# A change to a kernel

A Trainium2 kernel in Tile. Each change is traced through the code before it is run; then its result is given, and at the end why.

## The inputs

From the reference program:

~~~python
D_MODEL = 1024
BATCH = 1
SEQ = 1024
DEPTH = 2
GRID_W = 64
CTX_LEN = 256
N_MIXERS = 2
RET_HEADS = 4
RET_QK_DIM = D_MODEL // RET_HEADS
RET_V_DIM = 2 * D_MODEL // RET_HEADS
RET_CHUNK = 128
DECAY_EXP_FWD = 5.0
DECAY_EXP_BWD = 5.5
ROPE_BASE = 10000.0
CONV_WIDTH = 3
FFN_HIDDEN = -(-8 * D_MODEL // (3 * 256)) * 256
N_RET_LAYERS = (DEPTH + N_MIXERS - 1) // N_MIXERS
N_CONV_LAYERS = DEPTH // N_MIXERS
EPS = 1e-6
kernel_name = "hybrid_retention_shortconv_dit"
_drawn_inputs = setup_inputs
def setup_inputs(seed: int = 0) -> dict:
    key = jax.random.key(seed)
    ks = jax.random.split(key, 20)
    D, F = D_MODEL, FFN_HIDDEN
    nrm = jax.random.normal
    f32 = jnp.float32
    return {
        "x": nrm(ks[0], (BATCH, SEQ, D), f32),
        "c": nrm(ks[1], (BATCH, D), f32),
        "ctx": nrm(ks[2], (BATCH, CTX_LEN, D), f32),
        "c_ctx": nrm(ks[3], (D,), f32),
        "ada_w": nrm(ks[4], (DEPTH, D, 6 * D), f32) * (0.5 * D ** -0.5),
        "ada_b": nrm(ks[5], (DEPTH, 6 * D), f32) * 0.02,
        "norm_mix": 1.0 + 0.02 * nrm(ks[6], (DEPTH, D), f32),
        "norm_ffn": 1.0 + 0.02 * nrm(ks[7], (DEPTH, D), f32),
        "ret_w_qkvg": nrm(ks[8], (N_RET_LAYERS, D, 6 * D), f32) * D ** -0.5,
        "ret_w_o": nrm(ks[9], (N_RET_LAYERS, 2 * D, D), f32) * (2 * D) ** -0.5,
        "conv_w_in": nrm(ks[10], (N_CONV_LAYERS, D, 3 * D), f32) * D ** -0.5,
        "conv_w": nrm(ks[11], (N_CONV_LAYERS, CONV_WIDTH, D), f32) * CONV_WIDTH ** -0.5,
        "conv_w_out": nrm(ks[12], (N_CONV_LAYERS, D, D), f32) * D ** -0.5,
        "ffn_w1": nrm(ks[13], (DEPTH, D, F), f32) * D ** -0.5,
        "ffn_w3": nrm(ks[14], (DEPTH, D, F), f32) * D ** -0.5,
        "ffn_w2": nrm(ks[15], (DEPTH, F, D), f32) * F ** -0.5,
        "final_norm": 1.0 + 0.02 * nrm(ks[16], (D,), f32),
    }
def setup_inputs(seed=0):
    import zlib
    import numpy as np
    out = dict(_drawn_inputs(seed))
    spreads = {}
    factors = {'norm_mix': 3.885, 'norm_ffn': 6.457, 'final_norm': 2.85}
    for name, (base, spread) in spreads.items():
        noise = np.random.default_rng([zlib.crc32(name.encode()), seed]).standard_normal(out[name].shape)
        drawn = base * np.exp(spread * noise) if base else spread * noise
        out[name] = __import__('jax').numpy.asarray(drawn.astype(out[name].dtype))
    for name, factor in factors.items():
        out[name] = (out[name] * factor).astype(out[name].dtype)
    return out
~~~

## The kernel

This version passes the check below. Parts that the changes do not touch are left out, as marked.

~~~python
from collections import deque
from contextlib import ExitStack
import numpy as np
import concourse.bass as bass
import concourse.tile as tile
from concourse import mybir
from concourse._compat import with_exitstack
from concourse.masks import make_identity
F32 = mybir.dt.float32
F32R = mybir.dt.float32r
I32 = mybir.dt.int32
AF = mybir.ActivationFunctionType
ALU = mybir.AluOpType
P = 128
D = 1024
T = 1024
CTX = 256
TB = 512
NTB = T // TB
KT = D // P
HEADS = 4
DK = 256
DV = 512
NCH = T // P
NCX = CTX // P
FH = 2816
FT = FH // P
EPS = 1e-6
R_O = ((0, 6), (6, 6), (12, 4))
R_F = ((0, 6), (6, 6), (12, 6), (18, 4))
R_C = ((0, 4), (4, 4))
C_ADAB = 0
C_NMIX = 96
C_NFFN = 112
C_FIN = 128
C_CONV = 136
N_COLS = 160
N_UNITS = 38
N_EXTRA = 6
N_TILES = 13
@with_exitstack
def hybrid_kernel(ctx: ExitStack, tc: tile.TileContext, a: dict):
    nc = tc.nc
    const = ctx.enter_context(tc.tile_pool(name="const", bufs=1))
    up = ctx.enter_context(tc.tile_pool(name="up", bufs=N_UNITS))
    tp = ctx.enter_context(tc.tile_pool(name="tp", bufs=N_TILES))
    sm = ctx.enter_context(tc.tile_pool(name="sm", bufs=4))
    dr = ctx.enter_context(tc.tile_pool(name="dr", bufs=1, space=bass.MemoryType.DRAM))
    pp = ctx.enter_context(
        tc.tile_pool(name="pp", bufs=8, space=bass.MemoryType.PSUM, reuse_waits="tile")
    )
    def unit():
        return up.tile([P, 2, 512], F32R, tag="u", name="u")
    def raw():
        return up.tile([P, 1024], F32, tag="u", name="raw")
    def ttile():
        return tp.tile([P, 512], F32, tag="t", name="tt")
    first_phase = ExitStack()
    extra = {"e": first_phase.enter_context(tc.tile_pool(name="ep", bufs=N_EXTRA))}
    def raw2():
        return extra["e"].tile([P, 1024], F32, tag="e", name="raw2")
    def next_phase():
        first_phase.close()
        extra["l"] = ctx.enter_context(tc.tile_pool(name="lp", bufs=2 * N_EXTRA))
    def ttile2():
        return extra["l"].tile([P, 512], F32, tag="l", name="t2")
    def bank():
        return pp.tile([P, 512], F32, tag="p", name="ps")
    cols = const.tile([P, N_COLS], F32, name="cols")
    nc.sync.dma_start(cols, a["cols"])
    cc = const.tile([P, KT, 2], F32, name="cc")
    nc.sync.dma_start(cc, a["cc"])
    sc = const.tile([P, KT, 2], F32, name="sc")
    nc.scalar.activation(sc, cc, AF.Silu)
    ident = const.tile([P, P], F32, name="ident")
    make_identity(nc, ident)
    ones = const.tile([P, P], F32, name="ones")
    nc.vector.memset(ones, 1.0)
    hooks = deque()
    def unit_done(n=1):
        for _ in range(n):
            if hooks:
                hooks.popleft()()
    def flush():
        while hooks:
            hooks.popleft()()
    def nothing():
        pass
    def split(dst_hi, dst_lo, src, eng=None):
        nc.scalar.copy(dst_hi, src)
        (eng or nc.vector).tensor_sub(dst_lo, src, dst_hi.bitcast(F32))
    def mm3(ps, w_hi, w_lo, x_hi, x_lo, first, last, group=True):
        kw = {} if group else {"skip_group_check": True}
        nc.tensor.matmul(ps, w_hi, x_lo, start=first, stop=False, **kw)
        nc.tensor.matmul(ps, w_lo, x_hi, start=False, stop=False, **kw)
        nc.tensor.matmul(ps, w_hi, x_hi, start=False, stop=last, **kw)
    def rsqrt(dst, v, n):
        s = sm.tile([P, 8], I32, tag="rs_i", name="rs_i")
        nc.vector.tensor_scalar(
            s[:, :n], v.bitcast(I32), 1, None, op0=ALU.logical_shift_right
        )
        nc.vector.tensor_scalar(
            dst.bitcast(I32), s[:, :n], -1, 1597463007, op0=ALU.mult, op1=ALU.add
        )
        for _ in range(3):
            u = sm.tile([P, 8], F32, tag="rs_u", name="rs_u")
            nc.vector.tensor_tensor(u[:, :n], dst, dst, op=ALU.mult)
            nc.vector.scalar_tensor_tensor(
                u[:, :n], u[:, :n], -0.5, v, op0=ALU.mult, op1=ALU.mult
            )
            nc.vector.scalar_tensor_tensor(
                dst, u[:, :n], 1.5, dst, op0=ALU.add, op1=ALU.mult
            )
    def to_scale(s, gain):
        nc.vector.scalar_tensor_tensor(s, s, 1.0, gain, op0=ALU.add, op1=ALU.mult)
    def ada_raw(i, b):
        out = []
        for half in range(2):
            r = raw()
            nc.sync.dma_start(r, a["ada_w"][i, b, :, half * 1024 : (half + 1) * 1024])
            out += [r[:, k * 256 : (k + 1) * 256] for k in range(4)]
        return out
    mods = {
        (i, n): const.tile([P, KT], F32, name=f"ada_{i}_{n}")
        for i, n in ((0, 2), (0, 4), (0, 3), (0, 5), (1, 1), (1, 0), (1, 2), (1, 4), (1, 3), (1, 5))
    }
    gains = {(0, 4): C_NFFN, (1, 1): C_NMIX + 8, (1, 4): C_NFFN + 8}
    todo = deque((i, n, b) for i, n in mods for b in range(4))
    def ada_next(until=None):
        if not todo or (until is not None and todo[0][:2] == until):
            return
        i, n, b = todo.popleft()
        r = ada_raw(i, n * 4 + b)
        sums = ttile()[:, :256]
        nc.vector.tensor_scalar(sums, r[0], sc[:, 0, 0:1], None, op0=ALU.mult)
        for kt in range(1, KT):
            nc.vector.scalar_tensor_tensor(
                sums, r[kt], sc[:, kt, 0:1], sums, op0=ALU.mult, op1=ALU.add
            )
        def over_partitions():
            ps = bank()
            for j in range(2):
                nc.tensor.matmul(
                    ps[:, j : j + 1], sums[:, j * P : (j + 1) * P], ones[:, 0:1],
                    start=True, stop=True,
                )
            o = C_ADAB + i * 48 + n * 8 + b * 2
            out = mods[i, n][:, b * 2 : b * 2 + 2]
            nc.vector.tensor_tensor(out, ps[:, :2], cols[:, o : o + 2], op=ALU.add)
            if (i, n) in gains:
                to_scale(out, cols[:, gains[i, n] + b * 2 : gains[i, n] + b * 2 + 2])
        hooks.extend([nothing, over_partitions])
    def ada_both(i, chunk, mid=nothing):
        cps = bank()
        for half in range(2):
            ps = bank()
            for e in range(2):
                r = ada_raw(i, chunk * 4 + half * 2 + e)
                for kt in range(KT):
                    nc.tensor.matmul(
                        ps[:2, e * 256 : (e + 1) * 256], sc[:, kt], r[kt],
                        start=kt == 0, stop=kt == KT - 1,
                    )
            row = ttile()
            nc.scalar.copy(row[:2], ps[:2])
            if half == 0:
                mid()
            for n in range(4):
                c = half * 4 + n
                nc.tensor.transpose(
                    cps[:, 2 * c : 2 * c + 2], row[:2, n * P : (n + 1) * P], ident[:2, :2]
                )
        out = const.tile([P, KT, 2], F32, name=f"adab_{i}_{chunk}")
        o = C_ADAB + i * 48 + chunk * 8
        nc.vector.tensor_tensor(
            out, cps[:, : 2 * KT].rearrange("p (k v) -> p k v", v=2),
            cols[:, o : o + 8].unsqueeze(2).to_broadcast([P, KT, 2]), op=ALU.add,
        )
        return out
    def sq_add(acc, h, first, n=512, eng=nc.vector):
        if first:
            nc.scalar.activation(acc[:, :n], h, AF.Square)
        else:
            s = ttile()
            nc.scalar.activation(s[:, :n], h, AF.Square)
            eng.tensor_tensor(acc[:, :n], acc[:, :n], s[:, :n], op=ALU.add)
    def rstd_diag(acc, n):
        nb = n // P
        ps = bank()
        for j in range(nb):
            nc.tensor.matmul(
                ps[:, j : j + 1], acc[:, j * P : (j + 1) * P], ones[:, 0:1],
                start=True, stop=True,
            )
        v = sm.tile([P, 8], F32, tag="rs_v", name="rs_v")
# ... lines 196 to 198 left out
        y = sm.tile([P, 8], F32, tag="rs_y", name="rs_y")
# ... lines 200 to 206 left out
    def spread(dg, n):
        rb = bank()
        nc.tensor.matmul(rb[:, :n], ones, dg[:, :n], start=True, stop=True)
        return rb
    def modulated(dst_hi, dst_lo, h, s, sh, rb, n, eng=None):
        nc.vector.scalar_tensor_tensor(
            h, h, s, rb[:, :n], op0=ALU.mult, op1=ALU.mult
        )
        if eng is None:
            nc.scalar.activation(dst_hi, h, AF.Identity, bias=sh)
            nc.vector.scalar_tensor_tensor(
                dst_lo, h, sh, dst_hi.bitcast(F32), op0=ALU.add, op1=ALU.subtract
            )
        else:
            nc.scalar.activation(h, h, AF.Identity, bias=sh)
            split(dst_hi, dst_lo, h, eng)
    def load_raw(src, nk, alloc=raw):
        out = []
        for j in range(2):
            r = alloc()
            nc.sync.dma_start(r[:, : nk * P], src[:, j * nk * P : (j + 1) * nk * P])
            out.append(r)
        return out
    def load_pair(src, nk, other=()):
        raws = load_raw(src, nk)
        out = {}
        u, used = None, 4
        for j in range(2):
            kt = 0
            while kt < nk:
                if used == 4:
                    u, used = unit(), 0
                n = min(4 - used, nk - kt)
                s = slice(used * P, (used + n) * P)
                split(
                    u[:, 0, s], u[:, 1, s], raws[j][:, kt * P : (kt + n) * P],
                    nc.gpsimd if len(out) // 4 in other else nc.vector,
                )
                for k in range(n):
                    c = slice((used + k) * P, (used + k + 1) * P)
                    out[kt + k, j] = (u[:, 0, c], u[:, 1, c])
                used += n
                kt += n
        return out
    def product(xs, w, nk, tb, j):
        ps = bank()
        for kt in range(nk):
            x = xs[kt, tb]
            mm3(ps, *w[kt, j], x[:, 0], x[:, 1], kt == 0, kt == nk - 1)
        return ps
    def linear(xs, nk, blocks, tokens_first=False, between=None):
        def one(w, tb, consume):
            for j in range(2):
                consume(j, tb, product(xs, w, nk, tb, j), False)
                unit_done()
        ws = {}
        def weights(n):
            if n < len(blocks) and n not in ws:
                src = blocks[n][0]
                ws[n] = src if isinstance(src, dict) else load_pair(src, nk)
        weights(0)
        if tokens_first:
            for tb in range(NTB):
                for n, (_, consume, *_) in enumerate(blocks):
                    weights(n + 1)
                    one(ws[n], tb, consume)
                if between is not None:
                    between(tb)
        else:
            for n, (_, consume, *_) in enumerate(blocks):
                weights(n + 1)
                for tb in range(NTB):
                    one(ws[n], tb, consume)
    def from_dram(xs, src, k0, n, tbs=range(NTB)):
        for tb in tbs:
            for k in range(n):
                if (k, tb) not in xs:
                    t = ttile()
                    nc.sync.dma_start(t, src(k0 + k, tb))
                    x = unit()
                    split(x[:, 0], x[:, 1], t)
                    xs[k, tb] = x
    S_X = {4: "21-11", 5: "22", 2: "11", 3: "12-22", 1: "11+22", 6: "11+12", 7: "21+22"}
    S_W = {4: "22", 5: "11+12", 2: "21+22", 3: "11", 1: "11+22", 6: "21-11", 7: "12-22"}
    S_ORDER = (4, 5, 2, 3, 1, 6, 7)
    S_AHEAD = 4
    def combined(parts, name, eng):
        if len(name) == 2:
            return parts[name]
        t = ttile()
        op = ALU.add if name[2] == "+" else ALU.subtract
        eng.tensor_tensor(t, parts[name[:2]], parts[name[3:]], op=op)
        return t
    def s_operand(xs, b, n, kt):
        name = S_X[n]
        parts = {f"{i + 1}{j + 1}": (kt + 4 * i, j) for i in range(2) for j in range(2)}
        if name in parts and parts[name] in xs:
            return xs[parts[name]]
        t = combined(
            {k: b[v] for k, v in parts.items()}, name, nc.gpsimd if kt % 2 else nc.vector
        )
        u = unit()
        split(u[:, 0], u[:, 1], t)
        return u
    def strassen(xc, blocks, tail=(), alloc=raw):
        seq = [(p, n) for p in range(len(blocks)) for n in S_ORDER]
        raws, ws = {}, {}
        def load(p):
            if p < len(blocks) and p not in raws:
                r = load_raw(blocks[p][0], KT, alloc)
                raws[p] = {
                    f"{j + 1}{i + 1}": r[j][:, i * 512 : (i + 1) * 512]
                    for i in range(2) for j in range(2)
                }
        def weight(i):
            if i < len(seq):
                p, n = seq[i]
                t = combined(raws[p], S_W[n], nc.vector)
                u = unit()
                split(u[:, 0], u[:, 1], t)
                ws[i] = u
        ahead = [lambda: load(0)] + [lambda i=i: weight(i) for i in range(S_AHEAD)]
        return ahead, lambda: strassen_products(xc, blocks, tail, seq, ws, load, weight)
    def strassen_products(xc, blocks, tail, seq, ws, load, weight):
        banks, m = {}, {}
        for i, (p, n) in enumerate(seq):
            consume = blocks[p][1]
            if n == S_ORDER[0]:
                load(p + 1)
                blocks[p][2]()
                if p == len(blocks) - 1:
                    hooks.extend(tail)
            weight(i + S_AHEAD)
            first = {4: "v", 5: "z", 1: "x", 6: "y"}.get(n)
            where = first or {2: "v", 3: "z", 7: "x"}[n]
            if first:
                banks[where] = bank()
            ps, w = banks[where], ws.pop(i)
            for kt in range(4):
                c = slice(kt * P, (kt + 1) * P)
                x = xc[n][kt]
                mm3(
                    ps, w[:, 0, c], w[:, 1, c], x[:, 0], x[:, 1],
                    first is not None and kt == 0, kt == 3, False,
                )
            if n in (4, 5, 1):
                m[n] = ttile()
                nc.scalar.copy(m[n], ps)
            if n == 2:
                consume(1, 0, ps, False)
            if n == 3:
                consume(0, 1, ps, False)
                nc.vector.tensor_sub(m[4], m[4], m[5])
                nc.vector.tensor_add(m[5], m[4], ps)
# ... lines 361 to 366 left out
            if n == 7:
                nc.vector.tensor_add(m[4], m[4], ps)
                consume(0, 0, m[4], True)
            unit_done()
    def spilled(name, *counts, shape=(P, 512)):
        if not counts:
            return dr.tile(list(shape), F32, name=name)
        return [spilled(f"{name}_{i}", *counts[1:], shape=shape) for i in range(counts[0])]
    q_d = spilled("q_d", HEADS, 2, NTB)
    k_d = spilled("k_d", HEADS, (NCH + NCX) // 2)
    v_d = spilled("v_d", HEADS, NCH + NCX)
    g_d = spilled("g_d", HEADS, NCH)
    s_d = spilled("s_d", HEADS, NTB)
    og_d = spilled("og_d", HEADS, NTB, shape=(P, 4, 512))
    u_d = spilled("u_d", FT, NTB)
    h_d = spilled("h_d", KT, NTB)
    def piece(src):
        out = []
        for e in range(2):
            r = raw2()
            nc.sync.dma_start(r, src[:, e * 1024 : (e + 1) * 1024])
            out += [r[:, :512], r[:, 512:]]
        return out
    def in_parts(src):
        u = unit()
        split(u[:, 0], u[:, 1], src)
        return u
# ... lines 394 to 398 left out
    for kt, h in enumerate(ch):
        sq_add(acc, h, kt == 0, CTX)
    box = {}
    s1 = ada_both(0, 1, lambda: box.update(dg=rstd_diag(acc, CTX)))
    to_scale(s1, cols[:, C_NMIX : C_NMIX + 8].unsqueeze(2).to_broadcast([P, KT, 2]))
    ctx_blocks = [a["w_kc"][0, j] for j in range(2)]
    ctx_blocks += [a["w_v"][h // 2, h % 2] for h in range(HEADS)]
    c_raws, c_ws = {}, {}
    def ctx_load(n):
        if n < 2 * len(ctx_blocks):
            c_raws[n] = piece(ctx_blocks[n // 2][n % 2])
    def ctx_weight(b, kt):
        if b < len(ctx_blocks):
            c_ws[b, kt] = in_parts(c_raws[2 * b + kt // 4][kt % 4])
    def middle():
        rb = spread(box["dg"], CTX)
        for kt, h in enumerate(ch):
            nc.vector.scalar_tensor_tensor(
                h, h, s1[:, kt, 1:2], rb[:, :CTX], op0=ALU.mult, op1=ALU.mult
            )
        ctx_load(0)
        ctx_load(1)
        for kt in range(4):
            ctx_weight(0, kt)
    sh1 = ada_both(0, 0, middle)
    ac = {}
    for kt, h in enumerate(ch):
# ... lines 426 to 435 left out
    xc = {n: {} for n in S_ORDER}
    def load_x(tb):
        for kt in range(KT):
            nc.sync.dma_start(xt[kt, tb], a["xT"][kt, tb])
    def x_hooks(tb):
        box = {}
        def sq(k2):
            if k2 == 0:
                box["acc"] = ttile()
            for kt in (2 * k2, 2 * k2 + 1):
                sq_add(box["acc"], xt[kt, tb], kt == 0, TB, nc.gpsimd)
        def diag():
            box["dg"] = rstd_diag(box["acc"], TB)
        def mod(k2):
            if k2 == 0:
                box["rb"] = spread(box["dg"], TB)
            for kt in (2 * k2, 2 * k2 + 1):
                h = xt[kt, tb]
                nc.vector.scalar_tensor_tensor(
                    h, h, s1[:, kt, 0:1], box["rb"], op0=ALU.mult, op1=ALU.mult
                )
                nc.scalar.activation(h, h, AF.Identity, bias=sh1[:, kt, 0:1])
        out = [lambda k2=k2: sq(k2) for k2 in range(4)] + [diag]
        return out + [lambda k2=k2: mod(k2) for k2 in range(4)]
    def x_operand(n, kt):
        xc[n][kt] = s_operand({}, xt, n, kt)
    def operand_hooks(n):
        return [lambda kt=kt: x_operand(n, kt) for kt in range(4)]
    kdec = const.tile([P, HEADS, NCH + NCX, 2], F32, name="kdec")
    nc.scalar.dma_start(kdec, a["kdec"])
    odec = const.tile([P, HEADS, 2], F32, name="odec")
# ... lines 467 to 473 left out
    ss = [sm.tile([P, NCH], F32, name=f"ss{h}", bufs=1) for h in range(HEADS)]
    ys = [sm.tile([P, NCH], F32, name=f"ys{h}", bufs=1) for h in range(HEADS)]
    def chunk(n, d):
        return NCH + n if n < NCX else (n - NCX if d == 0 else NCH + NCX - 1 - n)
    def get(key, src):
        if key not in loaded:
            t = ttile()
            nc.sync.dma_start(t, src)
            loaded[key] = t
    def load_update(h, n, d):
        c = chunk(n, d)
        get(("k", h, c // 2, d), k_d[h][c // 2])
        get(("v", h, c), v_d[h][c])
    def load_read(h, n, d):
        c = chunk(n, d)
        for m in range(2):
            get(("q", h, c // 4, m), q_d[h][m][c // 4])
        if d == 0:
            get(("s", h, c // 4), s_d[h][c // 4])
            get(("v", h, c), v_d[h][c])
    def value(h, c):
        if (h, c) not in vs:
            v = loaded["v", h, c]
            t = unit()
            nc.scalar.copy(t[:, 0], v)
            nc.gpsimd.tensor_sub(t[:, 1], v, t[:, 0].bitcast(F32))
            vs[h, c] = t
    def prepare_update(h, n, d):
        c = chunk(n, d)
        k = loaded["k", h, c // 2, d][:, (c % 2) * DK : (c % 2 + 1) * DK]
        kd = kdec[:, h, c, d : d + 1]
        t = tp.tile([P, 2, DK], F32R, tag="t", name="kh")
        nc.scalar.activation(t[:, 0], k, AF.Copy, scale=kd)
        nc.vector.scalar_tensor_tensor(
            t[:, 1], k, kd, t[:, 0].bitcast(F32), op0=ALU.mult, op1=ALU.subtract
        )
        kh[h, n, d] = t
        value(h, c)
    def prepare_read(h, n, d):
        if d == 0:
            value(h, chunk(n, d))
    def prepare_queries(h, n, d):
        c = chunk(n, d)
        if (h, c // 4) not in qh:
            qh[h, c // 4] = []
            for m in range(2):
                t = unit()
                split(t[:, 0], t[:, 1], loaded["q", h, c // 4, m])
                qh[h, c // 4].append(t)
        if d == 0 and (h, c // 4) not in sh:
            t = unit()
            split(t[:, 0], t[:, 1], loaded["s", h, c // 4])
            sh[h, c // 4] = t
# ... lines 527 to 570 left out
    def rms(h):
        vv = sm.tile([P, 8], F32, tag="rs_v", name="rs_v")
        nc.vector.tensor_scalar(vv, ss[h], 1.0 / DV, EPS, op0=ALU.mult, op1=ALU.add)
        rsqrt(ys[h], vv, NCH)
    def gate(h, c):
        if c < NCH:
            gt = ttile()
            nc.sync.dma_start(gt, g_d[h][c])
            gates[h, c] = gt
    def finish(h, c):
        gt = gates[h, c]
        nc.vector.scalar_tensor_tensor(
            gt, part[h, c], ys[h][:, c : c + 1], gt, op0=ALU.mult, op1=ALU.mult
        )
        ot = bank()
# ... lines 586 to 594 left out
    def og_of(k, tb):
        return og_d[k // 4][tb][:, k % 4]
    seq = [(None, (0, 0))]
    for h in range(HEADS):
        for n in range(1, steps):
            nxt = (h, n) if n < steps - 1 else ((h + 1, 0) if h + 1 < HEADS else None)
            seq.append(((h, n) if n >= NCX else None, nxt))
    def ahead(i, on_read, on_update, d):
        if i < len(seq):
            if seq[i][0] is not None:
                on_read(*seq[i][0], d)
            if seq[i][1] is not None:
                on_update(*seq[i][1], d)
    def start():
        for i in range(3):
            for d in range(2):
                ahead(i, load_read, load_update, d)
        for d in range(2):
            ahead(0, prepare_read, prepare_update, d)
    def no_update(h, n, d):
        pass
    def ctx_out(b, t, ps):
        out = ttile()
        nc.scalar.copy(out, ps)
        if b >= 2:
            nc.scalar.dma_start(v_d[b - 2][NCH + t], out)
            return
        for e in range(2):
            nc.scalar.dma_start(
                k_d[2 * b + e][NCH // 2][:, t * DK : (t + 1) * DK], out[:, e * DK : (e + 1) * DK]
            )
    def ctx_layer():
        load_x(0)
        ctx_load(2)
        load_x(1)
        for kt in range(4, KT):
            ctx_weight(0, kt)
        for b in range(len(ctx_blocks)):
            ps = [bank() for _ in range(NCX)]
            for kt in range(KT):
                if kt % 4 == 0:
                    ctx_load(2 * b + 3 + kt // 4)
                ctx_weight(b + 1, kt)
                w = c_ws.pop((b, kt))
                for t in range(NCX):
                    x = ac[kt][:, :, t * P : (t + 1) * P]
                    mm3(ps[t], x[:, 0], x[:, 1], w[:, 0], w[:, 1], kt == 0, kt == KT - 1)
                if kt % 2 == 1:
                    unit_done()
            for t in range(NCX):
                ctx_out(b, t, ps[t])
    T_ORDER = (4, 2, 6, 3, 5, 1, 7)
    T_PIECE = {4: "22", 2: "21", 6: "11", 5: "12"}
    def by_tokens(blocks):
        seq = [(p, n) for p in range(len(blocks)) for n in T_ORDER]
        raws, ws = {}, {}
        def load(i):
            if i < len(seq) and seq[i][1] in T_PIECE:
                p, n = seq[i]
                name = T_PIECE[n]
                raws[p, name] = piece(blocks[p][0][int(name[0]) - 1, int(name[1]) - 1])
        def weight(i, kt):
            if i < len(seq):
                p, n = seq[i]
                parts = {k: r[kt] for (b, k), r in raws.items() if b == p}
                ws[i, kt] = in_parts(combined(parts, S_W[n], nc.vector))
        ahead = [lambda: load(0), lambda: load(1)]
        ahead += [lambda kt=kt: weight(0, kt) for kt in range(4)]
        return ahead, lambda at={}: by_tokens_products(blocks, seq, ws, load, weight, at)
    def by_tokens_products(blocks, seq, ws, load, weight, at):
        banks, pa, pb = {}, {}, {}
        for i, (p, n) in enumerate(seq):
            if i in at:
                at[i]()
            load(i + 2)
            while len(xc[n]) < 4:
                hooks.popleft()()
            consume = blocks[p][1]
            w = [ws.pop((i, kt)) for kt in range(4)]
            for t in range(4):
                weight(i + 1, t)
                own = n in (4, 6, 3, 1)
                if own:
                    banks[t] = bank()
                ps = banks[t]
                for kt in range(4):
                    x = xc[n][kt][:, :, t * P : (t + 1) * P]
                    mm3(
                        ps, x[:, 0], x[:, 1], w[kt][:, 0], w[kt][:, 1],
                        own and kt == 0, kt == 3, False,
                    )
                if n == 4:
                    pa[t] = ttile()
                    nc.scalar.copy(pa[t], ps)
                if n == 2:
                    consume(1, t, ps, False)
                    pb[t] = ttile()
                    nc.vector.tensor_sub(pb[t], pa[t], ps)
                if n in (6, 3, 1):
                    nc.vector.tensor_add(pb[t], pb[t], ps)
                if n in (3, 7):
                    nc.vector.tensor_add(pa[t], pa[t], ps)
                if n == 5:
                    consume(0, 4 + t, ps, False)
                    nc.vector.tensor_sub(pa[t], pa[t], ps)
                if n == 1:
                    consume(1, 4 + t, pb[t], True)
                if n == 7:
                    consume(0, t, pa[t], True)
                unit_done()
            blocks[p][2](n)
    def turned(h, c0, k2):
        ps = bank()
        for e in range(2):
            for m in range(2):
                o = e * DK + m * P
                nc.tensor.transpose(ps[:, o : o + P], k2[m][:, e * P : (e + 1) * P], ident)
        t = ttile()
        nc.scalar.copy(t, ps)
        nc.scalar.dma_start(k_d[h][c0 // 2], t)
    def scores(h, tb, qs, ks):
        ps = bank()
# ... lines 717 to 729 left out
    rope = {}
    def load_rope():
        rope["t"] = [raw(), raw()]
        for e in range(2):
            nc.scalar.dma_start(rope["t"][e], a["rope"][:, e])
        mask_t = ttile()
        nc.scalar.dma_start(mask_t, a["mask"])
        rope["mask"] = mask_t.rearrange("p (h i) -> p h i", h=HEADS)
    def rotary(alloc, done):
        early = {}
        def consume(j, tb, ps, own):
            cos, sin = (r[:, tb * TB : (tb + 1) * TB] for r in rope["t"])
            if not own:
                early[tb] = ttile(), ttile()
                for t, f in zip(early[tb], (cos, sin)):
                    nc.vector.tensor_tensor(t, ps, f, op=ALU.mult)
                return
            c, s = early.pop(tb)
            t = ttile()
            nc.gpsimd.tensor_tensor(t, ps, sin if j else cos, op=ALU.mult)
            nc.gpsimd.tensor_tensor(ps, ps, cos if j else sin, op=ALU.mult)
            r = alloc()
            out = [r[:, :TB], r[:, TB:]]
            if j:
                nc.vector.tensor_sub(out[0], c, t)
                nc.vector.tensor_add(out[1], s, ps)
            else:
                nc.vector.tensor_sub(out[0], t, s)
                nc.vector.tensor_add(out[1], ps, c)
            done(tb, out)
        return consume
    def head_blocks(h):
        qs = {}
        def queries(tb, out):
            qs[tb] = out
            for m in range(2):
                nc.scalar.dma_start(q_d[h][m][tb], out[m])
        def keys(tb, ks):
            hooks.append(nothing)
            hooks.append(lambda: scores(h, tb, qs[tb], ks))
            for e in range(2):
                part = [k[:, e * 2 * P : (e + 1) * 2 * P] for k in ks]
                hooks.append(lambda e=e, part=part: turned(h, tb * 4 + e * 2, part))
        return [
            (a["w_q"][h], rotary(raw2, queries), nothing),
            (a["w_k"][h], rotary(raw, keys), nothing),
        ]
    def valued(p):
        def consume(j, c, ps, own):
            t = ps
            if not own:
                t = ttile()
                nc.scalar.copy(t, ps)
            nc.scalar.dma_start(v_d[2 * p + j][c], t)
        return consume
    def gated(p):
        def consume(j, c, ps, own):
            t = ps if own else ttile()
            nc.scalar.activation(t, ps, AF.Silu)
            nc.scalar.dma_start(g_d[2 * p + j][c], t)
        return consume
    def between(n):
        if n in (2, 6, 3, 1, 7):
            ada_next()
    for tb in range(NTB):
        hooks.extend(x_hooks(tb))
        for n in ((4, 2), (6, 3, 5, 1, 7))[tb]:
            hooks.extend(operand_hooks(n))
    ctx_layer()
    v_ahead, v_products = by_tokens([(a["w_v"][p], valued(p), between) for p in range(2)])
    for f in v_ahead:
        f()
    v_products()
    flush()
    load_rope()
    mask = rope["mask"]
    qk_ahead, qk_products = strassen(xc, [x for h in range(HEADS) for x in head_blocks(h)], (), raw2)
    for f in qk_ahead:
        f()
    qk_products()
    flush()
    rope.clear()
    g_ahead, g_products = by_tokens([(a["w_g"][p], gated(p), between) for p in range(2)])
    for f in g_ahead:
        f()
    def close():
        next_phase()
        start()
    g_products({2 * len(T_ORDER) - 1: close})
    flush()
    xs_first = {}
    for i, (r, _) in enumerate(seq):
        for d in range(2):
            ahead(i, read, update, d)
            ahead(i + 1, prepare_read, prepare_update, d)
            ahead(i + 2, prepare_queries, no_update, d)
            ahead(i + 3, load_read, load_update, d)
            unit_done()
            if i == len(seq) - 3 + d:
                from_dram(xs_first, og_of, 0, 3 + 3 * d, (0,))
        if r is not None and r[1] == steps - 1:
            h = r[0]
            rms(h)
            for c in range(2):
                gate(h, c)
            hooks.append(nothing)
            hooks.extend(lambda h=h, c=c: finish(h, c) for c in range(NCH))
    n_first = R_O[0][1]
    w_first = load_pair(a["w_o"][:, : n_first * 256], n_first)
    from_dram(xs_first, og_of, 0, n_first)
    first = {}
    for n in range(4):
        first[n // 2, n % 2] = product(xs_first, w_first, n_first, n // 2, n % 2)
        unit_done(3 if n == 0 else 2)
    flush()
    H = {}
    def out_proj(src, ranges, w, gate, consume, residual, keep=True, pre=None, early=None):
        accs = [ttile() for _ in range(NTB)]
        o = 0
        for r, (k0, n) in enumerate(ranges):
            final = r == len(ranges) - 1
            blocks = []
            for pr in range(4):
                def add(j, tb, ps, _, pr=pr, r=r, final=final):
                    kt = pr * 2 + j
                    if r == 0:
                        H[kt, tb] = ttile2() if kt < N_EXTRA else ttile()
                        nc.sync.dma_start(H[kt, tb], residual(kt, tb))
                    h = H[kt, tb]
                    nc.vector.scalar_tensor_tensor(
                        h, ps, gate[:, kt : kt + 1], h, op0=ALU.mult, op1=ALU.add
                    )
                    if final:
                        sq_add(accs[tb], h, kt == 0)
                        if keep:
                            nc.scalar.dma_start(h_d[kt][tb], h)
                blocks.append([w[:, o : o + n * 256], add])
                o += n * 256
            if r == 0 and pre is not None:
                xs, ready = pre
                for (tb, j), ps in ready.items():
                    blocks[0][1](j, tb, ps, False)
                blocks.pop(0)
            else:
                xs = early if r == 0 and early is not None else {}
                blocks[0][0] = load_pair(blocks[0][0], n)
                from_dram(xs, src, k0, n)
            def between(tb):
                flush()
                box = []
                def diag():
                    box.append(rstd_diag(accs[tb], TB))
                def tiles():
                    consume(tb, spread(box[0], TB))
                hooks.extend([diag] + [nothing] * (1 - tb) + [tiles])
            linear(xs, n, blocks, final, between if final else None)
            if not final:
                ada_next()
    def h_of(kt, tb):
        return h_d[kt][tb]
    def u_of(k, tb):
        return u_d[k][tb]
    def modulator(xs, s, sh):
        def consume(tb, rb):
            for kt in range(KT):
                x = unit()
                modulated(
                    x[:, 0], x[:, 1], H[kt, tb], s[:, kt : kt + 1], sh[:, kt : kt + 1], rb, TB,
                    nc.gpsimd if kt % 3 == 1 else nc.vector,
                )
                xs[kt, tb] = x
        return consume
    def up_layer(xs, blocks, n_plain, tail):
        tiles = dict(H)
        xc = {}
        def operand(n):
            xc[n] = [s_operand(xs, tiles, n, kt) for kt in range(4)]
        hooks.extend(lambda n=n: operand(n) for n in (4, 3, 1, 6))
        linear(xs, KT, blocks[:n_plain], True)
        flush()
        for n in (5, 2, 7):
            operand(n)
        ahead, products = strassen(xc, blocks[n_plain:], tail)
        for f in ahead:
            f()
        products()
        flush()
    def ffn(i, xs, consume, keep):
        sv = {}
        def pair(pr):
            def act(j, tb, ps, own):
                t = ps if own else ttile()
                nc.scalar.activation(t, ps, AF.Silu)
                sv[pr, j, tb] = t
            def mul(j, tb, ps, own):
                t = sv.pop((pr, j, tb))
                nc.vector.tensor_tensor(t, t, ps, op=ALU.mult)
                nc.scalar.dma_start(u_d[pr * 2 + j][tb], t)
            return [(a["w1"][i, pr], act, ada_next), (a["w3"][i, pr], mul, nothing)]
        early = {}
        n = R_F[0][1]
        tail = [
            lambda: from_dram(early, u_of, 0, 4, (0,)),
            lambda: from_dram(early, u_of, 0, n, (0,)),
            lambda: from_dram(early, u_of, 0, n),
        ]
        up_layer(xs, [x for pr in range(FT // 2) for x in pair(pr)], 2, tail)
        out_proj(u_of, R_F, a[f"w2_{i}"], mods[i, 5], consume, h_of, keep, early=early)
    fx = {}
    out_proj(
        og_of, R_O, a["w_o"], mods[0, 2], modulator(fx, mods[0, 4], mods[0, 3]),
        lambda kt, tb: a["xT"][kt, tb], pre=(xs_first, first),
    )
    xs = {}
    ffn(0, fx, modulator(xs, mods[1, 1], mods[1, 0]), True)
    def conv_tap(k, ft):
        o = C_CONV + k * 8 + ft
        return cols[:, o : o + 1]
    cx = {}
    def conv_blocks(pr):
        def gates_c(j, tb, ps, own):
            t = ps
            if not own:
                t = ttile()
                nc.scalar.copy(t, ps)
            cx[pr, j, tb] = t
        def gated_x(j, tb, ps, own):
            t = cx[pr, j, tb]
            nc.vector.tensor_tensor(t, t, ps, op=ALU.mult)
        def conv(j, tb, ps, own):
            ft = pr * 2 + j
            y = ttile()
            x, other = cx[pr, j, tb], cx[pr, j, 1 - tb]
            nc.scalar.activation(y, x, AF.Copy, scale=conv_tap(1, ft))
            pieces = [(0, y[:, 1:], x[:, : TB - 1]), (2, y[:, : TB - 1], x[:, 1:])]
            if tb == 0:
                pieces.append((2, y[:, TB - 1 :], other[:, :1]))
            else:
                pieces.append((0, y[:, :1], other[:, TB - 1 :]))
            for k, dst, src in pieces:
                nc.vector.scalar_tensor_tensor(
                    dst, src, conv_tap(k, ft), dst, op0=ALU.mult, op1=ALU.add
                )
            nc.vector.tensor_tensor(y, y, ps, op=ALU.mult)
            nc.scalar.dma_start(u_d[ft][tb], y)
        return [
            (a["w_ci"][1, pr], gates_c, ada_next), (a["w_ci"][2, pr], gated_x, nothing),
            (a["w_ci"][0, pr], conv, ada_next),
        ]
    early = {}
    n = R_C[0][1]
    tail = [
        lambda: from_dram(early, u_of, 0, n, (0,)),
        lambda: from_dram(early, u_of, 0, n),
    ]
    up_layer(xs, [x for pr in range(4) for x in conv_blocks(pr)], 2, tail)
    fx = {}
    out_proj(
        u_of, R_C, a["w_co"], mods[1, 2], modulator(fx, mods[1, 4], mods[1, 3]), h_of, early=early
    )
    def result(tb, rb):
        for kt in range(KT):
            t = ttile()
            nc.vector.scalar_tensor_tensor(
                t, H[kt, tb], cols[:, C_FIN + kt : C_FIN + kt + 1], rb,
                op0=ALU.mult, op1=ALU.mult,
            )
            nc.sync.dma_start(a["outT"][kt * P : (kt + 1) * P, tb * TB : (tb + 1) * TB], t)
    ffn(1, fx, result, False)
    flush()
def _constants():
    tok = np.arange(T)
    n = DK // 4
    freqs = (10000.0 ** (-np.arange(n) / n)).astype(np.float32)
    ang = np.concatenate(
        [pos.astype(np.float32)[None] * freqs[:, None] for pos in (tok // 64, tok % 64)]
    ).astype(np.float64)
    rope = np.stack([np.cos(ang), np.sin(ang)], axis=1)
    h = np.arange(HEADS)
    lf = np.log1p(-np.exp2(-5.0 - h)).astype(np.float32).astype(np.float64)
    lb = np.log1p(-np.exp2(-5.5 - h)).astype(np.float32).astype(np.float64)
    scale = DK**-0.5
    p = np.arange(P)
    kdec = np.zeros((P, HEADS, NCH + NCX, 2), np.float64)
    for c in range(NCH):
        i = (c * P + p)[:, None]
        kdec[:, :, c, 0] = np.exp(-(i + 1) * lf) * scale
        kdec[:, :, c, 1] = np.exp((i - T) * lb) * scale
    for c in range(NCX):
        i = (c * P + p)[:, None]
        kdec[:, :, NCH + c, 0] = np.exp((CTX - 1 - i) * lf) * scale
        kdec[:, :, NCH + c, 1] = np.exp(i * lb) * scale
# ... lines 1022 to 1024 left out
    mask = both * np.exp(-(j + 1) * lf[None, :, None]) * scale
# ... lines 1026 to 1030 left out
    }
def _blocks(w, nk):
    return w.reshape(nk, P, -1, 2, P).transpose(2, 1, 3, 0, 4).reshape(-1, P, nk * 256)
def _col(v):
    return v.reshape(-1, KT, P).transpose(2, 0, 1).reshape(P, -1)
def _layout(i):
# ... lines 1037 to 1040 left out
    def pieces(x):
        x = x.reshape(2, 4, P, -1, 2, 512).transpose(3, 4, 0, 2, 1, 5)
        return x.reshape(-1, 2, 2, P, 2048)
    def rows(w2, ranges):
        return np.concatenate(
            [
                _blocks(w2[k0 * P : (k0 + n) * P], n).transpose(1, 0, 2).reshape(P, -1)
                for k0, n in ranges
            ], axis=1,
        )
# ... lines 1051 to 1078 left out
def kernel(**inputs):
# ... lines 1080 to 1084 left out
    for name, v in given.items():
        arrays[f"in_{name}"] = v
        aps[name] = nc.dram_tensor(
            f"in_{name}", v.shape, mybir.dt.from_np(v.dtype), kind="ExternalInput"
        ).ap()
    aps["outT"] = nc.dram_tensor("out_T", (D, T), F32, kind="ExternalOutput").ap()
# ... lines 1091 to 1095 left out
~~~

## The check

Each version is built for the chip and then run in the instruction-level simulator with its race detector on. The run must end, and the outputs must be finite and agree with the reference within bounds. A version can fail by a data race, a semaphore race, a deadlock, NaN or inf, wrong values, a read of memory that it has not written, or a refusal by the build. The simulator fills memory that was never written with NaN and refuses most reads of bytes that still belong to an earlier tile. Tile gives a tile its slot at its first write; tiles of one tag take their slots in the order in which the code first writes them, while other ready work may be reordered; a deadlock over slots is found when the kernel is built.

## Change 1, to the kernel above

~~~diff
--- before.py
+++ after.py
@@ -126,22 +126,25 @@
     }
     gains = {(0, 4): C_NFFN, (1, 1): C_NMIX + 8, (1, 4): C_NFFN + 8}
     todo = deque((i, n, b) for i, n in mods for b in range(4))
-    def ada_next(until=None):
-        if not todo or (until is not None and todo[0][:2] == until):
+    def ada_next():
+        if not todo:
             return
         i, n, b = todo.popleft()
         r = ada_raw(i, n * 4 + b)
-        sums = ttile()[:, :256]
-        nc.vector.tensor_scalar(sums, r[0], sc[:, 0, 0:1], None, op0=ALU.mult)
-        for kt in range(1, KT):
-            nc.vector.scalar_tensor_tensor(
-                sums, r[kt], sc[:, kt, 0:1], sums, op0=ALU.mult, op1=ALU.add
-            )
+        box = []
+        def rows(k0, k1):
+            if k0 == 0:
+                box.append(ttile()[:, :256])
+                nc.vector.tensor_scalar(box[0], r[0], sc[:, 0, 0:1], None, op0=ALU.mult)
+            for kt in range(max(k0, 1), k1):
+                nc.vector.scalar_tensor_tensor(
+                    box[0], r[kt], sc[:, kt, 0:1], box[0], op0=ALU.mult, op1=ALU.add
+                )
         def over_partitions():
             ps = bank()
             for j in range(2):
                 nc.tensor.matmul(
-                    ps[:, j : j + 1], sums[:, j * P : (j + 1) * P], ones[:, 0:1],
+                    ps[:, j : j + 1], box[0][:, j * P : (j + 1) * P], ones[:, 0:1],
                     start=True, stop=True,
                 )
             o = C_ADAB + i * 48 + n * 8 + b * 2
@@ -149,7 +152,10 @@
             nc.vector.tensor_tensor(out, ps[:, :2], cols[:, o : o + 2], op=ALU.add)
             if (i, n) in gains:
                 to_scale(out, cols[:, gains[i, n] + b * 2 : gains[i, n] + b * 2 + 2])
+        hooks.extend([nothing] + [lambda k=k: rows(k, k + 2) for k in range(0, KT, 2)])
         hooks.extend([nothing, over_partitions])
+    def urgent(work):
+        hooks.extendleft(reversed(work))
     def ada_both(i, chunk, mid=nothing):
         cps = bank()
         for half in range(2):
@@ -308,7 +314,7 @@
         u = unit()
         split(u[:, 0], u[:, 1], t)
         return u
-    def strassen(xc, blocks, tail=(), alloc=raw):
+    def strassen(xc, blocks, tail, alloc=raw):
         seq = [(p, n) for p in range(len(blocks)) for n in S_ORDER]
         raws, ws = {}, {}
         def load(p):
@@ -334,8 +340,10 @@
             if n == S_ORDER[0]:
                 load(p + 1)
                 blocks[p][2]()
-                if p == len(blocks) - 1:
-                    hooks.extend(tail)
+            if i == len(seq) - S_AHEAD:
+                tail()
+            while i not in ws:
+                hooks.popleft()()
             weight(i + S_AHEAD)
             first = {4: "v", 5: "z", 1: "x", 6: "y"}.get(n)
             where = first or {2: "v", 3: "z", 7: "x"}[n]
@@ -623,7 +631,7 @@
             nc.scalar.dma_start(
                 k_d[2 * b + e][NCH // 2][:, t * DK : (t + 1) * DK], out[:, e * DK : (e + 1) * DK]
             )
-    def ctx_layer():
+    def ctx_layer(tail):
         load_x(0)
         ctx_load(2)
         load_x(1)
@@ -631,6 +639,8 @@
             ctx_weight(0, kt)
         for b in range(len(ctx_blocks)):
             ps = [bank() for _ in range(NCX)]
+            if b == len(ctx_blocks) - 1:
+                urgent(tail)
             for kt in range(KT):
                 if kt % 4 == 0:
                     ctx_load(2 * b + 3 + kt // 4)
@@ -640,7 +650,7 @@
                     x = ac[kt][:, :, t * P : (t + 1) * P]
                     mm3(ps[t], x[:, 0], x[:, 1], w[:, 0], w[:, 1], kt == 0, kt == KT - 1)
                 if kt % 2 == 1:
-                    unit_done()
+                    unit_done(2 if b > 1 and kt % 4 == 1 else 1)
             for t in range(NCX):
                 ctx_out(b, t, ps[t])
     T_ORDER = (4, 2, 6, 3, 5, 1, 7)
@@ -658,8 +668,10 @@
                 p, n = seq[i]
                 parts = {k: r[kt] for (b, k), r in raws.items() if b == p}
                 ws[i, kt] = in_parts(combined(parts, S_W[n], nc.vector))
-        ahead = [lambda: load(0), lambda: load(1)]
-        ahead += [lambda kt=kt: weight(0, kt) for kt in range(4)]
+        def loads():
+            load(0)
+            load(1)
+        ahead = [loads] + [lambda kt=kt: weight(0, kt) for kt in range(4)]
         return ahead, lambda at={}: by_tokens_products(blocks, seq, ws, load, weight, at)
     def by_tokens_products(blocks, seq, ws, load, weight, at):
         banks, pa, pb = {}, {}, {}
@@ -667,7 +679,7 @@
             if i in at:
                 at[i]()
             load(i + 2)
-            while len(xc[n]) < 4:
+            while len(xc[n]) < 4 or len(ws) < 4:
                 hooks.popleft()()
             consume = blocks[p][1]
             w = [ws.pop((i, kt)) for kt in range(4)]
@@ -789,33 +801,30 @@
             nc.scalar.dma_start(g_d[2 * p + j][c], t)
         return consume
     def between(n):
-        if n in (2, 6, 3, 1, 7):
+        if n in (4, 6, 5, 7):
             ada_next()
     for tb in range(NTB):
         hooks.extend(x_hooks(tb))
         for n in ((4, 2), (6, 3, 5, 1, 7))[tb]:
             hooks.extend(operand_hooks(n))
-    ctx_layer()
-    v_ahead, v_products = by_tokens([(a["w_v"][p], valued(p), between) for p in range(2)])
-    for f in v_ahead:
-        f()
-    v_products()
-    flush()
-    load_rope()
-    mask = rope["mask"]
-    qk_ahead, qk_products = strassen(xc, [x for h in range(HEADS) for x in head_blocks(h)], (), raw2)
-    for f in qk_ahead:
-        f()
-    qk_products()
-    flush()
-    rope.clear()
+    v_ahead, v_products = by_tokens(
+        [(a["w_v"][p], valued(p), between if p else lambda n: None) for p in range(2)]
+    )
+    qk_ahead, qk_products = strassen(
+        xc, [x for h in range(HEADS) for x in head_blocks(h)], lambda: urgent(g_ahead), raw2
+    )
     g_ahead, g_products = by_tokens([(a["w_g"][p], gated(p), between) for p in range(2)])
-    for f in g_ahead:
-        f()
+    last = 2 * len(T_ORDER) - 1
     def close():
+        flush()
         next_phase()
         start()
-    g_products({2 * len(T_ORDER) - 1: close})
+    ctx_layer(v_ahead)
+    v_products({last - 1: load_rope, last: lambda: urgent(qk_ahead)})
+    mask = rope["mask"]
+    qk_products()
+    rope.clear()
+    g_products({last: close})
     flush()
     xs_first = {}
     for i, (r, _) in enumerate(seq):
@@ -909,7 +918,7 @@
         flush()
         for n in (5, 2, 7):
             operand(n)
-        ahead, products = strassen(xc, blocks[n_plain:], tail)
+        ahead, products = strassen(xc, blocks[n_plain:], lambda: hooks.extend(tail))
         for f in ahead:
             f()
         products()
~~~

### Trace

1. The hunks in diff order.
- `ada_next`: loses `until`. The eight vector ops on `sums` move into four hooks `rows`, plus one `nothing` in front. Touches tag "u" (two raws), tag "t" (`box[0]`), and one bank. A call now queues 7 hooks instead of 2.
- `urgent`: puts hooks at the front of the queue.
- `strassen`: `tail` becomes a callable.
- `strassen_products`: `tail()` runs at `i == len(seq) - 4`, and hooks are popped while `i not in ws`.
- `ctx_layer(tail)`: `urgent(tail)` in the last block, with 6 pops per block from b=2 on.
- `by_tokens`: two loads become one hook, and the pop loop also waits for `len(ws) < 4`.
- `between`: n in (4, 6, 5, 7) instead of (2, 6, 3, 1, 7), and the first w_v block gets a lambda that does nothing.
- Driver: layers run without flushes. `load_rope` runs at index 12 of v, and `close` flushes first.
- `up_layer`: passes `lambda: hooks.extend(tail)`.

2. Does `urgent` keep order? `extendleft(reversed(work))` leaves work[0] at the front, so a load precedes its weights.

3. Hooks in the context layer. Each `x_hooks` gives 4+1+4 = 9. With 8 and 20 operand hooks the total is 17+29 = 46. Blocks 0 and 1 pop 4 each, and blocks 2 to 4 pop 6 each, so 26 are gone. Block 5 pops the 5 hooks of `v_ahead` and one more, leaving 46-27 = 19. Both halves of x and operands 4 and 2 are complete, as is 6 for kt 0. v index 0 finds four weights and four operands. The remaining 19 hooks go 4 per step and end in step 4. Each operand set is complete before its step.

4. Slots of "u" in v. `xc` holds 28, current weights 4, next weights up to 4. An ada adds 2 and rope adds 2. At index 12 (n=1), `load_rope` and the ada queued after n=5 are both there. At t=2 the traced count is 28+4+3+2+2 = 39 against 38. Is that a deadlock? The first raw is freed by `rows(0, 2)` and `rows(2, 4)`. They read only `r`, `sc` and `box[0]`, and need no later first write of "u". They are ready work that may be placed before the waiting split, so the slot comes free.

5. Index 13: the front hooks are load(0) and weights 0 to 2 of qk, one per t. Count: 28+4+2+1+3 = 38. Weight 3 stays queued. qk index 0 finds ws[0], makes weight 4, then pops weight 3. `while i not in ws` therefore cannot drain an empty queue at index 3.

6. Tag "e", six slots. At qk index 52, weights 52 to 55 are made, so raws[7] is finished. Head 3's queries hold 2 tiles, and g's `loads` brings 4, which makes 6. A further `piece` in g waits for `scores`; its visible operands are `qs` and `ks`. The body of `scores` is left out; nothing printed makes it need a new "e" tile.

7. FFN strassen: 28 operands, 4 weights, 2+2 raws and 2 ada raws make 38, and `weight(i + S_AHEAD)` is the 39th. Product i needs only weights already made and frees its own slot, so the wait ends. The tail now starts three steps later, when more of `xc` has retired, and `flush()` after `products()` runs what is left.

8. Does anything read the ada raws or `box[0]` before their writes? `rows(0, 2)` creates `box[0]`, and `over_partitions` follows in queue order. Every layer that consumes mods is reached through a flush, so queued work completes. Whether enough work was queued is a separate count.

9. Calls needed. `mods` has ten entries with four calls each. (0,2) is calls 1-4, (0,4) 5-8, (0,3) 9-12, (0,5) 13-16, (1,1) 17-20, (1,0) 21-24, (1,2) 25-28, (1,4) 29-32, (1,3) 33-36, (1,5) 37-40.

10. Calls made before each use.
- v: only p=1 calls, for n=4, 6, 5, 7: 4. g: two blocks, 8. Sum 12.
- First `out_proj`, R_O, two non-final ranges: 14. Its gate (0,2) and its modulator (0,4), (0,3) need 12. Covered.
- ffn(0): 11 pairs, the first plain, so ten calls at `blocks[p][2]()`: 24. Its gate (0,5) needs 16. R_F has three non-final ranges: 27. Its modulator (1,1), (1,0) needs 24. Covered.
- Conv: 12 blocks, the first two plain. That leaves one `conv` of pr 0 and two calls for each of pr 1 to 3, so 7: 34. Gate (1,2) needs 28. Covered.
- R_C has one non-final range: 35. Its modulator reads (1,4), needing 32, and (1,3), needing 36.

Call 36 is missing.

11. Does the old code confirm the count? It made 5 calls in each of four token blocks, 20, then the same 2+10+3+7+1 = 23, so 43, which exceeds 40. The change drops 8, and 43-8 = 35 agrees. `linear` never runs a block's third entry, so plain blocks add nothing. The next call comes from `act` blocks in ffn(1), after the modulator.

12. What is read? Call 36 is (1, 3, b=3) and writes `mods[i, n][:, 6:8]`. In `modulator`, kt=6 and 7 take `sh[:, kt : kt + 1]` of `mods[1, 3]`, columns 6 and 7. The modulator passes an engine for every kt, so the reader is `nc.scalar.activation(h, h, AF.Identity, bias=sh)`. The Trainium skill on ScalarE's activation LUTs gives ACTIVATE as func(scale * in + bias), so the bias enters every element. The tile is a named one in `const` with bufs=1, and the other calls write only columns 0 to 5. Columns 6 and 7 hold the NaN fill. `flush()` in `between` cannot help, because the call itself was never made.

13. Consequence: h for kt 6 and 7 becomes NaN, goes into both parts of x, and through the w1 and w3 products reaches every hidden unit and `outT`. No later write repairs it.

14. Weighing. The slot pressures of steps 4 and 7 resolve by ready work. The missing thirty-sixth call is certain on every schedule. The cause is an unwritten part of a live tile, not another tile's bytes, so the expected sign is NaN from the fill rather than a refusal. A report as an unwritten read is the nearest alternative. The left-out lines could only change this by calling `ada_next`, and no printed line suggests it. The forecast is NaN, first at the modulator before the second FFN.

Verdict before the run: it produces NaN or inf (chance of passing: 6 in 100).

### Result

The version read memory that it had not written, or went out of bounds.

~~~text
RuntimeError: Attempt to read data for sbuf tensor ada_1_3_96 (id: 19) accessed memory that's uninitialized
~~~

## Trying a fix

Steps 10 to 12 found this. Sbuf tensor `ada_1_3_96` is `mods[1, 3]`, whose call 36 is never made before the R_C modulator; 96 and id 19 appear to be labels. One extra early `ada_next` must be supplied, where step 3's queue has drained.

~~~diff
--- before.py
+++ after.py
@@ -809,5 +809,8 @@
             hooks.extend(operand_hooks(n))
     v_ahead, v_products = by_tokens(
-        [(a["w_v"][p], valued(p), between if p else lambda n: None) for p in range(2)]
+        [
+            (a["w_v"][p], valued(p), between if p else lambda n: ada_next() if n == 5 else None)
+            for p in range(2)
+        ]
     )
     qk_ahead, qk_products = strassen(
~~~

Calls become 13 before the first `out_proj` and 36 before the last R_C range, whose first `unit_done()` pops run call 36 ahead of the modulator. The seven new hooks follow index 4 and drain in indices 5 and 6, so the second w_v block keeps its timing. Tag "u" needs 28+4+4+2 = 38, exactly its slots, without rope. A left-out tile held longer, or a fault hidden in the second FFN, is the remaining small risk. Chance of passing: 88 in 100.

The patched version passed the check.

The run confirms that the unwritten read is gone and that the outputs agree; the patched version was not run on a chip. The patch cures the fault: one real call is added, so call 36 is made and its hooks run in time. It gives up a small part of the change, the first w_v block free of ada work. The added call did not have to be early, as the try said: by the count, the third entry of `gated_x` could be `ada_next` instead, giving three calls before the reader. That form was not run. The slot total was not tested alone.

## Why change 1 failed

The rule is from the code: each quarter of a `mods` tile needs its own `ada_next` before its reader, and `flush()` runs only what is queued. Before the change, the 20 token-block calls protected these lines. A chip would be harmed too (not run): leftover SBUF contents would become the shift of kt 6 and 7, since ACTIVATE adds its bias to each element.

The trace in hindsight. The forecast was right about the cause, but wrong about how it would show. Steps 9 to 12 decided it. Step 14 is false at "NaN from the fill rather than a refusal": the simulator refused the read itself, so step 13's "h for kt 6 and 7 becomes NaN" was never reached. The build found no deadlock, which settles the slot doubts of steps 4 and 7, and that of step 6, which rested partly on the left-out body of `scores`.

To carry over. When a change moves or thins calls that each produce one piece of a later operand, total the calls made before every reader and compare with the index of the last piece it reads; a flush of queued work does not supply a call that was never made.
